# A change to a kernel

A Trainium2 kernel in raw Bass. Each change is traced through the code before it is run; then its result is given, and at the end why.

## The inputs

From the reference program:

~~~python
D_MODEL = 1024
BATCH = 1
SEQ = 512
DEPTH = 1
CHUNK = 64
MIX_WIDTH = D_MODEL
LRU_WIDTH = MIX_WIDTH // 2
ATT_WIDTH = MIX_WIDTH - LRU_WIDTH
LRU_BLOCKS = 8
LRU_BLOCK_W = LRU_WIDTH // LRU_BLOCKS
CONV_W = 4
LRU_C = 8.0
ATT_HEADS = 8
ATT_HEAD_DIM = ATT_WIDTH // ATT_HEADS
Q_BLOCK = 128
D_FF = -(-8 * D_MODEL // (3 * 256)) * 256
IN_COLS = 2 * LRU_WIDTH + 3 * ATT_WIDTH
EPS = 1e-6
GRID_W = 64
HEAD_DIM = 64
NA_HEADS = 8
NA_KH_MAX = 8
NA_KW = 16
NA_QBLK = 16
NA_BAND = 2 * NA_KW
NA_W = NA_HEADS * HEAD_DIM
GQA_HEADS = 8
GQA_KV_HEADS = 2
GQA_QBLK = 128
ROPE_THETA = 10000.0
GQA_Q_W = GQA_HEADS * HEAD_DIM
GQA_KV_W = GQA_KV_HEADS * HEAD_DIM
MEM_TOKENS = 256
MEM_HEADS = 4
MEM_HEAD_DIM = 128
MEM_W = MEM_HEADS * MEM_HEAD_DIM
N_BRANCH = 3
BRANCH_WIDTH = 512
GATE_W = N_BRANCH * D_MODEL
IN_W = 3 * NA_W + GQA_Q_W + 2 * GQA_KV_W + MEM_W + GATE_W
N_EXPERTS = 16
EC_CAPACITY_FACTOR = 2
D_FF_EXPERT = 1024
LN_EPS = 1e-5
RMS_EPS = 1e-6
NEG_INF = -1e30
def setup_inputs(seed=0):
    out = dict(first_inputs(seed))
    for name, value in second_inputs(seed + 1).items():
        if name != "x":
            out[name + "_2"] = value
    return out
def setup_inputs(seed=0):
    import zlib
    import numpy as np
    out = dict(_drawn_inputs(seed))
    spreads = {}
    factors = {'b_rg': 8.0,
     'b_ig': 8.0,
     'b_gate_2': 8.0,
     'na_rpb_2': 28.167,
     'gqa_q_gain_2': 8.0,
     'gqa_k_gain_2': 8.0,
     'ln2_b_2': 2.751}
    for name, (base, spread) in spreads.items():
        noise = np.random.default_rng([zlib.crc32(name.encode()), seed]).standard_normal(out[name].shape)
        drawn = base * np.exp(spread * noise) if base else spread * noise
        out[name] = __import__('jax').numpy.asarray(drawn.astype(out[name].dtype))
    for name, factor in factors.items():
        out[name] = (out[name] * factor).astype(out[name].dtype)
    return out
~~~

## The kernel

This version passes the check below. Parts that the changes do not touch are left out, as marked.

~~~python
from contextlib import ExitStack
import numpy as np
import concourse.bass as bass
from concourse import mybir
P = 128
S = 512
D = 1024
KT = D // P
TT = S // P
UC = 256
DFF = 2816
E = 16
CAP = 64
# ... lines 14 to 21 left out
ALPHA = 2.0 ** 0.25
# ... lines 23 to 28 left out
AX = mybir.AxisListType.X
C_ID, C_LT, C_NEG, C_NAM, C_ONE, C_TC = 0, 128, 256, 384, 480, 608
# ... lines 31 to 33 left out
V_GMIX, V_GFFN, V_CW, V_CB, V_BRG, V_BIG, V_LAM, V_GLRU, V_GATT, V_BG, V_GQ = 0, 8, 16, 32, 36, 40, 44, 48, 52, 56, 80
V_N = 80 + 128
V_GFIN = V_N
class Step:
    def __init__(self, kind, counts, after=None, kw=None, dst=None, src=None,
                 u=None, w=None, c0=0, K=KT, mode=None, evac=None, nt=S, row0=0, who=(), r0=0,
                 dh=None, dl=None, nf=0, T=TT, k0=0, cols=UC, scale=None, perm=False, f32=False, const=1.0, n0=0,
                 d=0, grow=None, rows=None,
                 att=None, h=0, half=0, n=0, hs=(), qt=(), nkt=(), a=None):
        self.kind, self.counts, self.after, self.kw, self.dst, self.src = kind, counts, after, kw, dst, src
        self.u, self.w, self.c0, self.K, self.mode, self.evac = u, w, c0, K, mode, evac
        self.nt, self.row0, self.who, self.r0 = nt, row0, who, r0
        self.dh, self.dl, self.nf, self.T, self.scale = dh, dl, nf, T, scale
        self.perm, self.f32, self.const, self.n0 = perm, f32, const, n0
        self.d, self.grow, self.rows = d, grow, rows
        self.k0, self.cols = k0, cols
        self.att, self.h, self.half, self.n, self.qt, self.nkt, self.a = att, h, half, n, qt, nkt, a
# ... lines 51 to 53 left out
    at = {}
    for st in plan:
        st.at = dict(at)
        for s, n in st.counts.items():
            at[s] = at.get(s, 0) + n
        st.end = dict(at)
    return at
def build(nc, x, w_in, w_out, w_ffn_in, w_ffn_out, mem, w_in2, w_memkv, w_branch, w_out2, w_router,
          w_gu, w_down, w_rg, w_ig, rows, rpb, vecs, consts, out):
    ctx = ExitStack()
    base = (nc.sbuf_base + 63) // 64 * 64
    def at(name, kb, shape, dt=F32):
        return nc.alloc_sbuf_tensor_at(name, shape, dt, offset=base + int(kb * 1024), align_bytes=32)
    def sem(name):
        return ctx.enter_context(nc.semaphore(name))
    XH = at("XH", 0, [P, KT, S], F32R)
    XL = at("XL", 16, [P, KT, S], F32R)
# ... lines 71 to 76 left out
    XN = at("XN", 64, [P, TT, D])
# ... lines 78 to 83 left out
    LI = at("LI", 88.5, [P, 4, S])
    YL_ = at("YL_", 80.5, [P, 4, S])
    SE = at("SE", 64, [P, 2, 2, S])
# ... lines 87 to 93 stand in the diff
    TMP = at("TMP", 189.5, [P, 4, S])
    VN = at("VN", 72, [P, TT, 512])
    GQT = at("GQT", 88, [P, TT, 512])
# ... lines 97 to 99 left out
    RAW = at("RAW", R0, [P, 2, KT * UC])
# ... lines 101 to 119 left out
    LNC = at("LNC", 180.9375, [P, 2, KT])
    GT = [at(f"GT{i}", kb, [P, 2, 2, S]) for i, kb in enumerate((72, 88, R0 + 40))]
    MG = at("MG", R0 + 48, [P, KT, S])
    X = at("X", 160.5, [P, TT, D])
    ONCE.update({n: [X[:, 2 * i + h, :] for h in range(2)] for i, n in enumerate(IN_X)})
    B48 = at("B48", 160.5, [P, 8, 8, 48])
    CST = at("CST", 176.5, [P, C_N1])
    VEC = at("VEC", 180, [P, V_N + KT])
    ST = at("ST", 181, [P, 128])
# ... lines 129 to 172 left out
    ps = [ctx.enter_context(nc.psum_tensor(f"bank{i}", [P, 512], F32)) for i in range(8)]
    LIN, SB, TR, PV = ps[0:3], ps[3:5], ps[5:7], ps[7]
    TXB = [TR[0], TR[1], SB[0], SB[1]]
    ident = CST[:, C_ID:C_ID + P]
    ROWS = CST[0:16, C_LT:C_LT + 256]
    wr_rows = CST[:, C_NEG:C_NEG + KT * E].rearrange("p (k e) -> p k e", e=E)
    TX8 = [TR[0], TR[1], SB[0], SB[1], LIN[1], LIN[2], LIN[0], TR[0]]
    ones = CST[:, C_ONE:C_ONE + P]
    def vec(c, n=1):
        return VEC[:, c:c + n]
# ... lines 183 to 189 stand in the diff
    consts_in, vec_in, mem_in, rows_in, b48_in, xre_in, out_in, bd_in, bd0, moe_in = (
        sem(n) for n in "consts_in vec_in mem_in rows_in b48_in xre_in out_in bd_in bd0 moe_in".split())
    xd = nc.dram_tensor("x_saved", (S, D), F32, kind="Internal").ap().rearrange("(t p) d -> p t d", p=P)
# ... lines 193 to 199 left out
    def wait(e, name, values, less=0):
        v = values.get(name, 0) - less
        if v > 0:
            e.wait_ge(s[name], v)
# ... lines 204 to 206 left out
    lin_of, prev_of = [], []
    def add(kind, counts, **kw):
        st = Step(kind, counts, **kw)
# ... lines 210 to 221 stand in the diff
            else:
                sh.append("act" if (r + len(units)) % 2 else "dve")
        counts = dict(w_hi=1, w_lo=1, res=nres, evA=sh.count("act"), evD=sh.count("dve"))
        if evac == "ffn":
            counts.update(act_hi=1, act_lo=1)
        if split:
            counts.update(res=split, evA=sh[:split].count("act"), evD=sh[:split].count("dve"))
        st = add("unit", counts, u=len(units), w=w, c0=c0, K=K, mode=mode, evac=evac, dst=dst, src=src,
                 nt=nt, row0=row0, who=sh, r0=len(results), k0=k0, cols=512 if mode == "wide" else UC, kw=kw)
        units.append(st)
        take_banks(st)
        st.now = range(split or nres)
        return st
    def rest(st, now=None):
# ... lines 236 to 243 left out
    def in_parts(*args, parts, **kw):
# ... lines 245 to 248 left out
    def take_banks(st):
        for r in range(len(st.who)):
            b = (len(results) if not lin_of else lin_of[-1] + 1) % (2 if narrow else 3)
            prev_of.append(max((i for i, c in enumerate(lin_of) if c == b), default=None))
            lin_of.append(b)
            results.append((st, r))
    def tx(src, dh, dl, nf, T, scale=None, perm=False, f32=False, const=1.0, **kw):
        st = add("tx", dict(tx_ps=nf, tx_hi=nf, tx_lo=0 if f32 else nf), src=src, dh=dh, dl=dl, nf=nf,
# ... lines 257 to 262 stand in the diff
    def attention(kind, heads, halves, fill, after):
        n = heads * halves
        mine = []
        narrow.append(True)
        def s_step(i):
            h, half = divmod(i, halves)
            if kind == "stick":
                half = halves - 1 - half
# ... lines 271 to 282 left out
        def x_step(i):
            add("X", dict(p=2), a=mine[i])
        def n_step(i):
            mine[i].norm = add("N", dict(rcp=1, pn=1), a=mine[i])
        def fill_step(i):
            for f in fill.get(i, ()):
                f()
        def t_step(i):
            add("T", dict(tr=1), a=mine[i])
# ... lines 292 to 298 stand in the diff
            for f, lag in turn:
                if f is fill_step or 0 <= i - lag < n:
                    f(i - lag)
        narrow.clear()
        return mine[-1].o
    win, win2 = w_in[0], w_in2[0]
# ... lines 305 to 309 left out
    rms(X, XN, D, ready=x_in)
    tx(XN, XH, XL, KT, TT, scale=V_GMIX, feeds="x", by_token=True)
# ... lines 312 to 347 left out
        st = add("lnorm", dict(res=1, evA=1, lrs=1), after=qkv[1], who=["act"], r0=len(results))
        take_banks(st)
    def out_half(j, h, unit=unit, **kw):
        return unit(w_out[0], 512 * j, 4, "wide", "accX", src=("xl", "ya")[h], row0=512 * h, part=h, **kw)
# ... lines 352 to 354 left out
    fill = {0: [q1[0]], 1: [q1[1]], 2: [k1[0]], 3: [lambda: keyed.append(k1[1]())], 4: [v1[0]],
            5: [lambda: qkv.append(v1[1]())],
            6: [lambda: add("lsquare", dict(ysq=1), after=qkv[1]), lambda: add("lsum", dict(ysm=1)), memk(0)],
            7: [lambda: add("lsplit", dict(yhi=4, ylo=4), after=qkv[1])], 8: [memk(1), norm_sum],
# ... lines 359 to 371 stand in the diff
        for k0 in (0, 4):
            for j in range(2):
                last = f0 + k0 + 4 >= 22 and j == 1
                made = unit(w_ffn_out[0], 512 * j, min(4, nf - k0), "wide", "accX", src="a", k0=k0,
                            row0=P * (f0 + k0), later=max(0, nf - k0 - 4), split=2 * last, lows_later=last)
                if last:
                    add("ahead", {}, u=len(units))
# ... lines 379 to 385 stand in the diff
        return (win2, 512 + UC * j, KT, "F", evac), dict(dst=lambda r: KTT[:, 2 * j + r, :], scale=1.0)
    def nav(j):
        return (win2, 1024 + UC * j, KT, "T", "copy"), dict(dst=lambda r: VN[:, 2 * r:2 * r + 2, UC * j:UC * j + UC])
    def gqm(j):
        return (win2, 2304 + UC * j, KT, "F", "scaled"), dict(dst=lambda r: QM[:, 2 * j + r, :], scale=float(P) ** -0.5)
# ... lines 391 to 394 left out
    def branch(g, j):
        return (w_branch[0, g], UC * j, 4, "F", "branch"), dict(src=f"y{g}", g=g, j=j)
    def whole(part):
        args, kw = part
        return unit(*args, **kw)
    def pieces_of(*parts):
        return [f for args, kw in parts for f in in_two(*args, **kw)]
    bands = []
# ... lines 403 to 409 stand in the diff
            bias = add("bias", {})
    kvu = [unit(win2, 2048, KT, "T", "copy", dst=lambda r: KVT[:, 2 * r:2 * r + 2, :], split=1)]
    def rope_tile(t):
        add("rope", dict(rope=1, rxn=1, rope_p=1), half=t, after=kvu[t // 2])
# ... lines 414 to 439 left out
    tx(GQT, QG, None, 4, TT, f32=True, const=0.125, loose=True)
# ... lines 441 to 464 left out
    for k0 in (0, 4):
# ... lines 466 to 471 left out
    total = number(plan)
    res_shares = []
    a = d = 0
    for st, r in results:
# ... lines 476 to 478 left out
    tx_free = []
    h = l = 0
    for st in txs:
# ... lines 482 to 507 left out
        bank = TR[b][:, :].rearrange("p (k q) -> p k q", k=2)
# ... lines 509 to 520 left out
    def evacuated(e, n):
        a, d = res_shares[n]
        if a:
            e.wait_ge(s["evA"], a)
        if d:
            e.wait_ge(s["evD"], d)
    def score_bank_free(e, a, j):
# ... lines 528 to 532 left out
        if q is not None:
            b = atts[q // 2]
            name = {"stick": "e_ab", "na": "mx"}.get(b.att)
            if name:
                e.wait_ge(s[name], b.at.get(name, 0) + q % 2 + 1)
            else:
                e.wait_ge(s["p"], q + 1)
    def shaped(st, bank):
        if st.mode == "F":
            return bank[:, :st.nt]
        if st.mode == "wide":
            return bank[:, :]
        return bank[:, :].rearrange("p (t c) -> p t c", t=2)
    def features(a):
        if a.att == "stick":
            q = slice(a.qt[0] * P, a.qt[0] * P + P)
            return PV[:, 0:P], YAH[:, a.h, q], YAL[:, a.h, q]
        hi, lo = (YH3, YL3) if a.att == "gqa" else (YH2, YL2)
        if a.att == "mem":
            q = slice(2 * a.half * P, 2 * a.half * P + 2 * P)
            return PV[:, 0:2 * P], hi[:, a.h, q], lo[:, a.h, q]
        if a.att == "gqa":
            q = slice(a.half * P, a.half * P + P)
# ... lines 556 to 561 stand in the diff
                RT[:, 2, :].rearrange("p (i h c) -> p i h c", i=2, h=10))
    def rotate(engine, link, t, two, i, factors, op):
        xn = rope_views()[0]
# ... lines 565 to 576 left out
    row1_ps, spread1, row_ps, spread, resid, whole = (sem(n) for n in "row1_ps spread1 row_ps spread resid whole".split())
    (used, oht, ssr, gth, xsc, su, hm, tp, hc, yh, yl, sct, acc) = (
        sem(n) for n in "used oht ssr gth xsc su hm tp hc yh yl sct acc".split())
# ... lines 580 to 591 left out
    def weight(n, f, wide=512):
# ... lines 593 to 600 left out
    ids, dup, rows_out, row7 = (sem(n) for n in "ids dup rows_out row7".split())
    S_STD, S_REC, S_MEAN, S_PART = (4, 5, 6, 7, 118, 42), (8, 9, 10, 11, 119, 43), (96, 98, 100, 102, 116, 40), (48, 60, 72, 84, 104, 16)
    def experts_sp(sp):
# ... lines 604 to 608 left out
        def load(n):
# ... lines 610 to 613 left out
            for h in range(2):
                if n == AFTER_LOGITS and h:
                    sp.wait_ge(s["lg2"], 1)
# ... lines 617 to 677 left out
            nc.gpsimd.tensor_tensor(X[:, t, :], X[:, t, :], LN2R[:, 1, :], ALU.add).then_inc(s["fnr"], 1)
        pool.wait_ge(s["ftn"], TT + 1)
        nc.gpsimd.tensor_tensor(ROW6[:, :], ROW6[:, :], LN2R[:, 1, :], ALU.add).then_inc(s["fnr"], 1)
# ... lines 681 to 689 left out
    def experts_act(act, chain):
        A = nc.scalar.activation
# ... lines 692 to 695 left out
        for k in range(0, KT, 2):
            act.wait_ge(s["xt_ps"], k + 1)
            A(X2T[:, k, :], TX8[k][:, :], ACT.Identity, scale=LNC[:, 0, k:k + 1],
              bias=LNC[:, 1, k:k + 1]).then_inc(s["xtA"], 1)
# ... lines 700 to 713 left out
        A(LTR[:, :], CST[:, C_LT:C_LT + P], ACT.Identity, scale=-1.0,
          bias=CST[:, C_ONE:C_ONE + 1]).then_inc(s["rtok"], 1)
# ... lines 716 to 727 left out
        def residual_rows(q):
            act.wait_ge(row1_ps, q + 1)
            A(LN1R[:, q // 2, 512 * (q % 2):512 * (q % 2) + 512], LIN[q % 2][:, :], ACT.Copy,
              scale=ALPHA).then_inc(spread1, 1)
# ... lines 732 to 734 left out
        def root(n):
            act.wait_ge(s["fms"], n + 1)
            A(ST[:, S_STD[n]:S_STD[n] + 1], ST[:, S_MEAN[n] + 1:S_MEAN[n] + 2], ACT.Sqrt,
              bias=CST[:, C_EPS5:C_EPS5 + 1]).then_inc(s["fsd"], 1)
# ... lines 739 to 742 left out
        def tokens(p, batches):
            for d in (2 * j + i for j in batches for i in range(2)):
                act.wait_ge(gth, KT * p + d + 1)
                bank = SB[d % 2][:, 0:QE * CAP]
                A(XS[p % 2][:, d, :, :], bank.rearrange("p (e c) -> p e c", e=QE), ACT.Identity,
                  scale=LNC[:, 0, d:d + 1], bias=LNC[:, 1, d:d + 1]).then_inc(xsc, 1)
# ... lines 749 to 761 left out
        for kind, g in todo:
# ... lines 763 to 800 left out
    def experts_dve(dve, chain):
        V, link = nc.vector, chain.link
# ... lines 803 to 826 left out
        V.tensor_reduce(THR[:, :], VMX[:, :], AX, ALU.min).then_inc(s["top"], 1)
# ... lines 828 to 833 left out
        V.tensor_tensor(CHO[:, 1], LGT[:, :, :], least, ALU.is_equal).then_inc(s["top"], 1)
# ... lines 835 to 845 left out
        def slot_columns(p):
# ... lines 847 to 849 left out
            for e in range(2):
                half = slice(CAP * e, CAP * e + CAP)
# ... lines 852 to 911 left out
        for idx, (kind, x) in enumerate(todo):
# ... lines 913 to 965 left out
        T = nc.tensor
# ... lines 967 to 1144 left out
        for n, (kind, x, c) in enumerate(order):
# ... lines 1146 to 1219 left out
    def _(sp):
        for t in range(TT):
            sp.dma_start(X[:, t, :], xv[t]).then_inc(x_in[t], 16)
        for st in plan:
            if st.kind == "unit":
# ... lines 1225 to 1229 left out
                dst = RAW[:, u % 2, :K * st.cols].rearrange("p (k c) -> p k c", c=st.cols)
# ... lines 1231 to 1246 left out
    def _(pool):
# ... lines 1248 to 1266 left out
        for st in plan:
# ... lines 1268 to 1276 left out
            elif st.kind == "band":
                wait(pool, "evA", st.at)
                wait(pool, "evD", st.at)
                cols = slice(256 * st.half, 256 * st.half + 256)
# ... lines 1281 to 1315 left out
    def _(act):
        chain = Chain(act, "act_chain")
        link = chain.link
        A = nc.scalar.activation
# ... lines 1320 to 1323 left out
        eps6, eps5, one = CST[:, C_EPS6:C_EPS6 + 1], CST[:, C_EPS5:C_EPS5 + 1], CST[:, C_ONE:C_ONE + 1]
# ... lines 1325 to 1337 left out
        def evacuate(st, now):
# ... lines 1339 to 1344 left out
            for r in now.now:
                n, who = st.r0 + r, st.who[r]
                bank = LIN[lin_of[n]]
                if st.evac == "ffn" and r == 1:
                    act.wait_ge(s["evD"], res_shares[n][1])
# ... lines 1350 to 1356 left out
                elif st.evac == "gate":
                    wait(act, "evD", now.at)
                    ins = A(gate_home(st.kw["g"], st.kw["j"])[:, r, :], bank[:, :], ACT.Tanh, scale=0.5,
                            bias=vec(V_BG + 8 * st.kw["g"] + 2 * st.kw["j"] + r))
# ... lines 1361 to 1379 left out
        def exponentials(a):
            n = a.n
            if n >= 2:
                act.wait_ge(s["tr"], n - 1)
                wait(act, "rcp", a.at, 1)
            for j in range(2):
                nk = a.nkt[j] * P
                act.wait_ge(s["mx"], a.at.get("mx", 0) + j + 1)
# ... lines 1388 to 1391 left out
        for st in plan:
            k = st.kind
            if k == "unit":
                split_hi(st.u + 1)
                evacuate(st, st)
            elif k == "rest":
                evacuate(st.a, st)
# ... lines 1399 to 1405 stand in the diff
                    A(dst, src, ACT.Copy, scale=scale).then_inc(s["tx_hi"], 1)
                    if "by_token" in st.kw and f == KT // 2 - 1:
                        half = slice(KT // 2 * UC, KT * UC)
                        A(WH[:, 0, half], RAW[:, 0, half], ACT.Copy).then_inc(s["w_hi"], 1)
            elif k == "rms" and "ready" in st.kw:
                for t in range(TT):
# ... lines 1412 to 1415 left out
                    A(ST[:, 4 + t:5 + t], ST[:, t:t + 1], ACT.Sqrt, scale=1.0 / st.d, bias=eps6).then_inc(s["sd"], 1)
                split_hi(0)
                act.wait_ge(vec_in, 16)
            elif k == "rms":
# ... lines 1420 to 1422 left out
                for t in range(TT):
                    wait(act, "evD", st.at, TT - 1 - t)
# ... lines 1425 to 1427 left out
                    A(ST[:, 4 + t:5 + t], ST[:, t:t + 1], ACT.Sqrt, scale=1.0 / st.d, bias=eps6).then_inc(s["sd"], 1)
            elif k == "ln":
                for t in range(TT):
                    act.wait_ge(s["ms"], st.at.get("ms", 0) + t + 1)
                    A(ST[:, 4 + t:5 + t], ST[:, 97 + 2 * t:98 + 2 * t], ACT.Sqrt,
                      bias=CST[:, C_EPS5:C_EPS5 + 1]).then_inc(s["sd"], 1)
                    if t < TT - 1:
                        act.wait_ge(s["rc"], st.at.get("rc", 0) + t + 1)
                        A(X[:, t, :], X[:, t, :], ACT.Identity, scale=ST[:, 8 + t:9 + t],
                          bias=ST[:, 12 + t:13 + t]).then_inc(s["t1A"], 1)
                    if t < EARLY:
                        act.wait_ge(s["t1A"], t + 1)
                        A(X2H[:, t, :], X[:, t, :], ACT.Copy).then_inc(s["x2h"], 1)
            elif k == "ahead":
                split_hi(st.u)
            elif k == "lgate":
                for c in range(4):
                    for w, dst in enumerate((LR, LI)):
                        act.wait_ge(s["gmm"], 2 * c + w + 1)
                        A(dst[:, c, :], (SB, TR)[c % 2][w][:, :], ACT.Sigmoid,
                          bias=vec((V_BRG, V_BIG)[w] + c)).then_inc(s["sig"], 1)
            elif k == "lprep":
# ... lines 1450 to 1452 left out
                A(ST[:, 32:36], ST[:, 32:36], ACT.Ln, bias=one).then_inc(s["lexp"], 1)
# ... lines 1454 to 1462 left out
            elif k == "lroot":
                wait(act, "evA", st.after.end)
                wait(act, "evD", st.after.end)
                A(LG[:, :, :], LG[:, :, :], ACT.Gelu_apprx_tanh).then_inc(s["lsq"], 1)
                act.wait_ge(s["lm2"], 1)
                A(LTH[:, :, :], LTH[:, :, :], ACT.Sqrt).then_inc(s["lsq"], 1)
            elif k == "lsquare":
                act.wait_ge(s["lrec"], 1)
                wait(act, "res", st.after.end)
                A(YSQ[:, :, :], YL_[:, :, :], ACT.Square).then_inc(s["ysq"], 1)
            elif k == "lnorm":
                act.wait_ge(s["res"], st.r0 + 1)
                A(ST[:, 32:36], LIN[lin_of[st.r0]][:, 0:TT], ACT.Sqrt, scale=1.0 / 512, bias=eps6).then_inc(s["evA"], 1)
                act.preload_act_table_set("sigmoid_and_others")
            elif k == "lsplit":
                wait(act, "res", st.after.end)
                for c in range(4):
                    A(XH[:, c, :], YL_[:, c, :], ACT.Copy, scale=vec(V_GLRU + c)).then_inc(s["yhi"], 1)
            elif k == "rope":
                act.wait_ge(s["rms_q"], st.half + 1)
                A(ST[:, 114:124], ST[:, 104:114], ACT.Sqrt, bias=eps6).then_inc(s["rsd_q"], 1)
# ... lines 1484 to 1489 left out
            elif k == "C":
                act.wait_ge(s["tr"], st.a.n + 1)
                if st.a.n:
                    act.wait_ge(s["pv"], st.a.n)
                for o, i in pieces(st.a, 0):
# ... lines 1495 to 1506 stand in the diff
                act.wait_ge(s["pv"], st.a.n + 1)
                if st.a.att == "mem":
                    wait(act, "res", b0_last.end)
                A(hi, src, ACT.Copy).then_inc(s["ohi"], 1)
            elif k == "msplit":
                wait(act, "evD", st.at)
                wait(act, "res", st.at)
                for f in range(st.n0, st.n0 + st.n):
                    A(XH[:, f, :], MG[:, f, :], ACT.Copy, scale=0.5).then_inc(s["ms_hi"], 1)
        experts_act(act, chain)
    @block.vector
    def _(dve):
        chain = Chain(dve, "dve_chain")
        link = chain.link
        V = nc.vector
# ... lines 1522 to 1535 left out
        def evacuate(st, now):
            for r in now.now:
# ... lines 1538 to 1544 left out
                if st.evac == "ffn":
                    f = st.kw["f"]
                    dve.wait_ge(s["evA"], res_shares[n][0])
                    V.tensor_tensor(FP[:, f % 2, :], bank[:, :], FG[:, f % 2, :], ALU.mult).then_inc(s["evD"], 1)
                    dve.wait_ge(s["evD"], res_shares[n][1])
# ... lines 1550 to 1552 left out
                elif st.evac == "accX":
                    dve.wait_ge(s["evD"], st.at["evD"])
                    if "part" in st.kw:
                        dve.wait_ge(s["rat" if st.kw["part"] else "lrs"], 1)
                        c = 32 + 4 * st.kw["part"] + r
                        V.scalar_tensor_tensor(xs, shaped(st, bank), ST[:, c:c + 1], xs, ALU.mult,
                                               ALU.add).then_inc(s["evD"], 1)
                        continue
                    V.tensor_tensor(xs, shaped(st, bank), xs, ALU.add).then_inc(s["evD"], 1)
                    if st.u >= last_mix.u - 1:
                        dve.wait_ge(s["evD"], res_shares[n][1])
                        c = 48 + 12 * r + 6 * (st is last_mix)
                        link(V.bn_stats(ST[:, c:c + 6], xs))
                    if st is last_mix:
                        V.bn_aggr(ST[:, 96 + 2 * r:98 + 2 * r], ST[:, 48 + 12 * r:60 + 12 * r].rearrange(
# ... lines 1568 to 1573 stand in the diff
                elif st.evac == "branch":
                    dve.wait_ge(s["evA"], now.at["evA"])
                    m, g = MG[:, 2 * st.kw["j"] + r, :], gate_home(st.kw["g"], st.kw["j"])[:, r, :]
                    if st.kw["g"] == 0:
                        V.scalar_tensor_tensor(m, g, 1.0, bank[:, :], ALU.add, ALU.mult).then_inc(s["evD"], 1)
                    else:
                        link(V.scalar_tensor_tensor(g, g, 1.0, bank[:, :], ALU.add, ALU.mult))
                        V.tensor_tensor(m, m, g, ALU.add).then_inc(s["evD"], 1)
                else:
                    V.tensor_copy(st.dst(r), shaped(st, bank)).then_inc(s["evD"], 1)
        def deviation(t):
            dve.wait_ge(s["sd"], ln1.at.get("sd", 0) + t + 1)
# ... lines 1586 to 1610 left out
        def maxima(a):
            n, v = a.n, [0, 0]
            for i in range(0 if a.att == "na" else 2, 3):
                for j in range(2):
# ... lines 1615 to 1631 left out
                    else:
                        V.tensor_reduce(ST[:, 16 + c:17 + c], src, AX, ALU.max, negate=True).then_inc(s["mx"], 1)
                        continue
                    v[j] = chain.sign(ins)
        def output(a):
            n = a.n
            src, hi, lo = features(a)
            dve.wait_ge(s["ohi"], a.o.end["ohi"])
# ... lines 1640 to 1645 stand in the diff
            n = st.a.n
            c = 2 * (n % 2)
            dve.wait_ge(s["p"], 2 * n + 2)
            wait(dve, "pn", st.at, 1)
            V.reciprocal(ST[:, 24 + c:26 + c], ST[:, 20 + c:22 + c]).then_inc(s["rcp"], 1)
        def rope(st):
            H = 10
            xn, t12, _ = rope_views()
            wait(dve, "evA", st.after.end)
            wait(dve, "evD", st.after.end)
# ... lines 1656 to 1676 left out
        for st in plan:
            k = st.kind
            if k == "unit":
                if not st.kw.get("lows_later"):
# ... lines 1681 to 1683 left out
                evacuate(st.a, st)
            elif k == "N":
                reciprocals(st)
# ... lines 1687 to 1693 stand in the diff
                        ins = V.tensor_tensor(lo, src, hi, ALU.subtract)
                    else:
                        ins = V.scalar_tensor_tensor(lo, src, vec(st.scale + f), hi, ALU.mult, ALU.subtract)
                    ins.then_inc(s["tx_lo"], 1)
                    if "by_token" in st.kw and f == KT // 2 - 1:
                        half = slice(KT // 2 * UC, KT * UC)
# ... lines 1700 to 1702 left out
            elif k == "rms" and "ready" in st.kw:
                for t in range(TT):
# ... lines 1705 to 1707 left out
                    V.tensor_scalar(XN[:, t, :], X[:, t, :], ST[:, 8 + t:9 + t], None, ALU.mult).then_inc(s["nrm"], 1)
# ... lines 1709 to 1711 left out
            elif k == "rms":
                if st is fin:
                    dve.wait_ge(gfin_in, 16)
                for t in range(TT):
# ... lines 1716 to 1719 left out
                    V.tensor_scalar(st.dst[:, t, :], st.src[:, t, :], r, None, ALU.mult).then_inc(s["nrm"], 1)
            elif k == "grow":
                dve.wait_ge(rows_in, 16)
                for t in range(TT):
                    V.tensor_tensor(X[:, t, :], XN[:, t, :], GFIN[:, :], ALU.mult).then_inc(s["grown"], 1)
            elif k == "ln":
                wait(dve, "evD", st.at)
                dve.wait_ge(s["sd"], st.end["sd"])
                link(V.reciprocal(ST[:, 11:12], ST[:, 7:8]))
                V.tensor_scalar(X[:, TT - 1, :], X[:, TT - 1, :], ST[:, 102:103], ST[:, 11:12],
                                ALU.subtract, ALU.mult).then_inc(s["t1D"], 1)
# ... lines 1731 to 1733 left out
                V.tensor_copy(WR[:, :, 0:E], wr_rows).then_inc(s["wrp"], 1)
                dve.wait_ge(lnc_in, 32)
            elif k == "conv":
                wait(dve, "evA", st.after.end)
                wait(dve, "evD", st.after.end)
# ... lines 1739 to 1776 left out
                link(V.tensor_tensor(YSQ[:, 0:2, :], YSQ[:, 0:2, :], YSQ[:, 2:4, :], ALU.add))
                V.tensor_tensor(YSQ[:, 0, :], YSQ[:, 0, :], YSQ[:, 1, :], ALU.add).then_inc(s["ysm"], 1)
            elif k == "lnorm":
# ... lines 1780 to 1788 stand in the diff
                for c in range(4):
                    dve.wait_ge(s["yhi"], c + 1)
                    V.scalar_tensor_tensor(XL[:, c, :], YL_[:, c, :], vec(V_GLRU + c), XH[:, c, :].bitcast(F32),
# ... lines 1792 to 1794 left out
            elif k == "S" and st.att != "stick":
                maxima(st)
            elif k == "C" and st.counts["ptD"]:
                dve.wait_ge(s["tr"], st.a.n + 1)
                if st.a.n:
                    dve.wait_ge(s["pv"], st.a.n)
# ... lines 1801 to 1807 left out
            elif k == "msplit":
                for f in range(st.n0, st.n0 + st.n):
                    wait(dve, "ms_hi", st.at, st.n0 - f - 1)
                    V.scalar_tensor_tensor(XL[:, f, :], MG[:, f, :], 0.5, XH[:, f, :].bitcast(F32),
                                           ALU.mult, ALU.subtract).then_inc(s["ms_lo"], 1)
        experts_dve(dve, chain)
    @block.tensor
    def _(pe):
        T = nc.tensor
        pe.wait_ge(consts_in, 32)
        def product(st, now):
# ... lines 1819 to 1828 left out
            if st.src == "ya":
                wait(pe, "o", stick_last.end)
# ... lines 1831 to 1833 left out
            fresh = plan[i0 - 1] if i0 else None
            if fresh is not None and fresh.kind == "tx" and fresh.kw.get("feeds") == st.src:
                step_by = (s["tx_lo"], fresh.at.get("tx_lo", 0) + 1, fresh.kw.get("k0", 0))
            else:
                step_by = None
# ... lines 1839 to 1842 left out
            else:
                wait(pe, "tx_lo", fresh.at)
            if st.u >= mix_first:
                wait(pe, "ms_lo", st.at, st.kw["later"])
            waited = set()
            def tile_there(k):
                if step_by and k not in waited and k >= step_by[2]:
                    waited.add(k)
                    pe.wait_ge(step_by[0], step_by[1] + k - step_by[2])
            for r in now.now:
# ... lines 1853 to 1858 stand in the diff
                        if st.u == 0 and k == KT // 2:
                            pe.wait_ge(s["w_lo"], 1)
                        tile_there(k)
                        hi, lo = XHs[:, k, :st.nt], XLs[:, k, :st.nt]
                        T.matmul(bank[:, :st.nt], wh[:, k, c], hi, start=k == 0, stop=False)
                        T.matmul(bank[:, :st.nt], wh[:, k, c], lo, start=False, stop=False)
                        ins = T.matmul(bank[:, :st.nt], wl[:, k, c], hi, start=False, stop=k == st.K - 1)
                elif st.mode == "wide":
                    t = slice(r * P, r * P + P)
                    for k in range(st.K):
                        tile_there(st.k0 + k)
                        hi, lo = XHs[:, st.k0 + k, t], XLs[:, st.k0 + k, t]
# ... lines 1871 to 1886 left out
        def qk(a, j):
# ... lines 1888 to 1896 left out
            if a.att == "gqa":
                return QG[b:b + 64, h2, qc], KG[b:b + 64, h // 4, :]
            return QM[:, h, qc], MKT[:, h, :]
        def scores(a, j):
            q, kk = qk(a, j)
            o = score_bank(a, j)[:, 0:a.nkt[j] * P]
            if a.att == "na":
# ... lines 1904 to 1913 stand in the diff
                return VT[:, kt, 64 * h:64 * h + 64]
            if a.att == "na":
                return VB[:, a.qt[j], kt, 64 * h:64 * h + 64]
            if a.att == "gqa":
                return KVT[:, kt, 128 + 64 * (h // 4):192 + 64 * (h // 4)]
            return MV[:, kt, P * h:P * h + P]
        for st in plan:
# ... lines 1921 to 1925 left out
            elif k == "tx":
# ... lines 1927 to 1938 left out
                wait(pe, "rope", st.at)
                wait(pe, "rope_p", st.at)
                banks_idle(st)
# ... lines 1942 to 1960 stand in the diff
                pe.wait_ge(s["conv"], 2)
                banks_idle(st)
                for c in range(4):
# ... lines 1964 to 1968 left out
            elif k == "lnorm":
                pe.wait_ge(s["ysm"], 1)
                bank_free(pe, st, st.r0)
                for t in range(TT):
# ... lines 1973 to 1981 stand in the diff
                wait(pe, "tx_hi", st.keyed.end)
                for name in ("sig", "tx_hi", "tx_lo"):
# ... lines 1984 to 1986 left out
            elif k == "T":
                pe.wait_ge(s["p"], 2 * st.a.n + 2)
                if st.a.att != "stick":
                    pe.wait_ge(s["pn"], st.a.norm.end["pn"])
                banks_idle(st)
                for j in range(2):
                    for kt in range(st.a.nkt[j]):
                        c = (kt % 2) * 256 + j * P
                        ins = T.transpose(TR[kt // 2][:, c:c + P], PB[:, st.a.n % 2, j, kt * P:kt * P + P], ident)
                ins.then_inc(s["tr"], 1)
            elif k == "O":
                a = st.a
                for name in ("band0", "band1", "evA", "evD"):
# ... lines 2000 to 2005 stand in the diff
                    if a.att == "mem":
                        ins = T.matmul(PV[:, 0:2 * P], values(a, 0, kt), PT[:, kt, 0:2 * P], start=first, stop=last)
                        continue
# ... lines 2009 to 2016 stand in the diff
def _constants():
    c = np.zeros((P, C_N), np.float32)
# ... lines 2019 to 2033 left out
    for at, f in ((C_COS, np.cos), (C_SIN, np.sin)):
# ... lines 2035 to 2037 left out
def kernel(**inputs):
# ... lines 2039 to 2041 left out
    def cols(v):
# ... lines 2043 to 2057 left out
    args = {k: nc.dram_tensor(k, v.shape, F32, kind="ExternalInput").ap() for k, v in arrays.items()}
    args["out"] = nc.dram_tensor("out", (1, S, D), F32, kind="ExternalOutput").ap()
    build(nc, **args)
    return _run(nc, [arrays], core_ids=[0]).results[0]["out"]
~~~

## The check

Each version is built for the chip and then run in the instruction-level simulator with its race detector on. The run must end, and the outputs must be finite and agree with the reference within bounds. A version can fail by a data race, a semaphore race, a deadlock, NaN or inf, wrong values, a read of memory that it has not written, or a refusal by the build. The simulator fills memory that was never written with NaN and refuses most reads of bytes that still belong to an earlier tile.

## Change 1, to the kernel above

~~~diff
--- before.py
+++ after.py
@@ -87,7 +87,8 @@
     SK = at("SK", 72, [P, 2, 2, S])
     SC = at("SC", 201.5, [P, 2, S + 1])
     MSK = at("MSK", 205.5625, [P, S])
-    SQ = at("SQ", 80, [P, P])
+    SQ = at("SQ", 185.5, [P, 2, P])
+    SQA = at("SQA", 186.5, [P, TT, P])
     YAL = at("YAL", 88.5, [P, 4, S], F32R)
     YH2 = at("YH2", 64, [P, 4, S], F32R)
     YL2 = at("YL2", 80, [P, 4, S], F32R)
@@ -183,7 +184,7 @@
     raw_in = [sem(f"raw_in{i}") for i in range(2)]
     names = """w_hi w_lo res evA evD act_hi act_lo tx_ps tx_hi tx_lo ms sd rc nrm conv gmm sig ysm w0_hi w0_lo
                lexp lgl lt lm2 lsq lin lrec ysq yhi ylo grown qk mx e_ab p tr ptA ptD pv o rope rxn rope_p
-               ms_hi ms_lo saved band0 band1 x2h x2l lgp lgs afp af top ixp rtok cols colg rcp pn ohi t1A t1D wrp xt_ps xtA xtD lgc lg2 sq ass rat lrs asq arc fms fsd fnr ftn""".split()
+               ms_hi ms_lo saved band0 band1 x2h x2l lgp lgs afp af top ixp rtok cols colg rcp pn ohi t1A t1D wrp xt_ps xtA xtD lgc lg2 sq ass rat lrs sqa arc fms fsd fnr ftn""".split()
     names.extend(["rms_q", "rsd_q"])
     s = {n: sem(n) for n in names}
     x_in = [sem(f"x_in{t}") for t in range(TT)]
@@ -210,12 +211,12 @@
         plan.append(st)
         return st
     def unit(w, c0, K, mode, evac, dst=None, src="x", nt=S, row0=0, k0=0, split=0, **kw):
-        nres = {"F": 2, "T": nt // 256, "wide": TT}[mode]
+        nres = {"F": 2, "T": nt // 256, "wide": nt // P}[mode]
         sh = []
         for r in range(nres):
             if evac == "ffn":
                 sh.append("act" if r == 0 else "dve")
-            elif evac in ("accX", "mixX", "branch"):
+            elif evac in ("accX", "mixX", "branch", "onto"):
                 sh.append("dve")
             elif evac in ("gate", "naq", "scaled"):
                 sh.append("act")
@@ -257,6 +258,12 @@
                  T=T, scale=scale, perm=perm, f32=f32, const=const, n0=len(txs), kw=kw)
         txs.extend([st] * nf)
         return st
+    def tx_bank(st, f):
+        if "six" not in st.kw:
+            return TXB[(st.n0 + f) % 4]
+        return (*TXB, PV, LIN[st.kw["six"]])[f % 6]
+    def tx_before(st, f):
+        return st.n0 + f - (6 if "six" in st.kw else 4)
     def rms(src, dst, d, grow=None, **kw):
         return add("rms", dict(sd=TT, rc=TT, nrm=TT), src=src, dst=dst, d=d, grow=grow, kw=kw)
     atts = []
@@ -292,7 +299,8 @@
         def c_step(i):
             mine[i].c = add("C", dict(ptA=1, ptD=int(mine[i].nkt[1] > 2)), a=mine[i])
         def o_step(i):
-            mine[i].o = add("O", dict(pv=1, o=1, ohi=1, sq=int(kind == "stick")), a=mine[i])
+            mine[i].o = add("O", dict(pv=1, o=1, ohi=1, sq=int(kind == "stick"),
+                                                sqa=int(kind == "stick" and mine[i].h > 0)), a=mine[i])
         turn = (((s_step, 0), (w_step, 0), (t_step, 1), (c_step, 1), (o_step, 2), (fill_step, 0)) if kind == "stick" else
                 ((s_step, 0), (o_step, 3), (t_step, 2), (c_step, 2), (x_step, 0), (n_step, 1), (fill_step, 0)))
         for i in range(n + max(lag for _, lag in turn)):
@@ -359,13 +367,16 @@
             **dict(zip((9, 10, 12, 13, 14, 15, 16, 17),
                        ([f] for j in range(2) for f in out_half(j, 0, in_parts, parts=TT))))}
     stick_last = attention("stick", 4, 4, fill, lambda i: qkv[i // 8])
-    add("asum", dict(ass=1, asq=1, arc=1, rat=1), after=stick_last)
     add("gains", {})
-    for j in range(2):
-        out_half(j, 1)
+    ya = [f for j in range(2) for f in out_half(j, 1, in_parts, parts=TT)]
+    add("asum", dict(arc=1, rat=1), after=stick_last)
+    ya[0]()
+    add("token_sums", dict(ass=1))
+    for f in ya[1:]:
+        f()
     rms(X, XN, D, after=plan[-1])
     memv(0)()
-    tx(XN, XH, XL, KT, TT, scale=V_GFFN, feeds="x")
+    tx(XN, XH, XL, KT, TT, scale=V_GFFN, feeds="x", six=(lin_of[-1] + 2) % 3)
     for f0, nf in ((0, 8), (8, 8), (16, 6)):
         for f in range(f0, f0 + nf):
             unit(w_ffn_in[0], P * f, KT, "F", "ffn", f=f - f0)
@@ -379,7 +390,7 @@
                     rest(made)
     fin = rms(X, XN, D, after=plan[-1], out=True)
     mem_last = memv(1)()
-    txx = tx(XN, XH, XL, KT, TT, scale=V_GFIN, feeds="x")
+    tx(XN, XH, XL, KT, TT, scale=V_GFIN, feeds="x", six=lin_of[-1], after=mem_last)
     def naq(j):
         return (win2, UC * j, KT, "F", "naq"), dict(dst=lambda r: QT[:, 2 * j + r, :])
     def nak(j, evac="copy"):
@@ -403,7 +414,8 @@
     def na_band():
         bands.append(add("band", {f"band{len(bands) // 4}": 16 * 4}, half=len(bands) // 4, h=len(bands) % 4))
     for j in range(2):
-        unit(win2, 1536 + UC * j, KT, "T", "copy", dst=lambda r, j=j: GQT[:, 2 * r:2 * r + 2, UC * j:UC * j + UC])
+        half = unit(win2, 1536, 4, "wide", "onto" if j else "copy", dst=lambda r: GQT[:, r, :], k0=4 * j, row0=512 * j,
+                    base=half if j else None)
         if j == 0:
             add("grow", dict(grown=TT))
             save = add("save", dict(saved=16))
@@ -556,6 +568,8 @@
             return PV[:, 0:P], hi[:, a.h, q], lo[:, a.h, q]
         hi, lo = (v[:, a.h, :].rearrange("p (r b c) -> p b c r", r=8, b=4)[:, a.half] for v in (hi, lo))
         return PV[:, 0:P].rearrange("p (c r) -> p c r", c=16), hi, lo
+    def square_home(a):
+        return SQA[:, a.qt[0], :] if a.h == 0 else SQ[:, a.n % 2, :]
     def rope_views():
         return (RT[:, 0, :].rearrange("p (h c) -> p h c", h=10),
                 RT[:, 1, :].rearrange("p (i h c) -> p i h c", i=2, h=10),
@@ -1399,7 +1413,7 @@
             elif k == "tx":
                 for f in range(st.nf):
                     act.wait_ge(s["tx_ps"], st.n0 + f + 1)
-                    src, dst = TXB[(st.n0 + f) % 4][:, :st.T * P], st.dh[:, f, :]
+                    src, dst = tx_bank(st, f)[:, :st.T * P], st.dh[:, f, :]
                     if "by_token" in st.kw:
                         src = ps[f][:, :]
                     scale = st.const if st.scale is None else vec(st.scale + f)
@@ -1495,12 +1509,14 @@
                     ins = A(o, i, ACT.Copy)
                 ins.then_inc(s["ptA"], 1)
             elif k == "asum":
-                act.wait_ge(s["asq"], 1)
-                A(ST[:, 36:40], ST[:, 124:128], ACT.Sqrt, scale=1.0 / 512, bias=eps6).then_inc(s["arc"], 1)
+                act.wait_ge(s["ass"], 1)
+                A(ST[:, 36:40], PV[:, 256:256 + TT], ACT.Sqrt, scale=1.0 / 512, bias=eps6).then_inc(s["arc"], 1)
             elif k == "O" and st.a.att == "stick":
                 src, hi, _ = features(st.a)
                 act.wait_ge(s["pv"], st.a.n + 1)
-                A(SQ[:, :], src, ACT.Square).then_inc(s["sq"], 1)
+                if st.a.n >= 6:
+                    act.wait_ge(s["sqa"], st.a.n - 5)
+                A(square_home(st.a), src, ACT.Square).then_inc(s["sq"], 1)
                 A(hi, src, ACT.Copy, scale=vec(V_GATT + st.a.h)).then_inc(s["ohi"], 1)
             elif k == "O":
                 src, hi, _ = features(st.a)
@@ -1568,6 +1584,9 @@
                             "p (i c) -> p i c", i=2)).then_inc(s["ms"], 1)
                         if r < TT - 1:
                             deviation(r)
+                elif st.evac == "onto":
+                    evacuated(dve, st.kw["base"].r0 + r)
+                    V.tensor_tensor(st.dst(r), shaped(st, bank), st.dst(r), ALU.add).then_inc(s["evD"], 1)
                 elif st.evac == "mixX":
                     dve.wait_ge(xre_in, 16)
                     V.scalar_tensor_tensor(xs, xs, ALPHA, shaped(st, bank), ALU.mult, ALU.add).then_inc(s["evD"], 1)
@@ -1640,6 +1659,12 @@
             if a.att == "stick":
                 V.scalar_tensor_tensor(lo, src, vec(V_GATT + a.h), hi.bitcast(F32), ALU.mult,
                                        ALU.subtract).then_inc(s["o"], 1)
+                if a.h:
+                    dve.wait_ge(s["sq"], n + 1)
+                    if n > 4:
+                        dve.wait_ge(s["sqa"], n - 4)
+                    total = SQA[:, a.qt[0], :]
+                    V.tensor_tensor(total, total, square_home(a), ALU.add).then_inc(s["sqa"], 1)
                 return
             V.tensor_tensor(lo, src, hi.bitcast(F32), ALU.subtract).then_inc(s["o"], 1)
         def reciprocals(st):
@@ -1687,7 +1712,7 @@
             elif k == "tx" and not st.f32:
                 for f in range(st.nf):
                     dve.wait_ge(s["tx_hi"], tx_free[st.n0 + f][0])
-                    src, hi, lo = TXB[(st.n0 + f) % 4][:, :st.T * P], st.dh[:, f, :].bitcast(F32), st.dl[:, f, :]
+                    src, hi, lo = tx_bank(st, f)[:, :st.T * P], st.dh[:, f, :].bitcast(F32), st.dl[:, f, :]
                     if "by_token" in st.kw:
                         src = ps[f][:, :]
                     if st.scale is None:
@@ -1780,9 +1805,6 @@
                 wait(dve, "evA", st.end)
                 V.reciprocal(ST[:, 32:36], ST[:, 32:36]).then_inc(s["lrs"], 1)
             elif k == "asum":
-                dve.wait_ge(s["ass"], 1)
-                V.tensor_reduce(ST[:, 124:128], PV[:, 256:272].rearrange("p (h t) -> p t h", h=4), AX,
-                                ALU.add).then_inc(s["asq"], 1)
                 dve.wait_ge(s["arc"], 1)
                 V.reciprocal(ST[:, 36:40], ST[:, 36:40]).then_inc(s["rat"], 1)
             elif k == "lsplit":
@@ -1853,6 +1875,8 @@
                 n = st.r0 + r
                 bank = LIN[lin_of[n]]
                 bank_free(pe, now, n)
+                if step_by and fresh.kw.get("six") == lin_of[n]:
+                    tile_there(5)
                 if st.mode == "F":
                     c = slice(P * r, P * r + P)
                     for k in range(st.K):
@@ -1904,10 +1928,6 @@
                 o = o.rearrange("p (r c) -> p r c", r=8)
             score_bank_free(pe, a, j)
             T.matmul(o, q, kk, start=True, stop=True).then_inc(s["qk"], 1)
-        def square_sum(a):
-            c = 256 + 4 * a.h + a.qt[0]
-            pe.wait_ge(s["sq"], a.n + 1)
-            return T.matmul(PV[:, c:c + 1], SQ[:, :], ones[:, 0:1], start=True, stop=True)
         def values(a, j, kt):
             h = a.hs[j]
             if a.att == "stick":
@@ -1942,19 +1962,21 @@
                 wait(pe, "p", st.at)
                 wait(pe, "e_ab", st.at)
                 for f in range(st.nf):
-                    n = st.n0 + f
-                    if f >= 4:
-                        hi, lo = tx_free[n - 4]
+                    bank = tx_bank(st, f)
+                    if tx_before(st, f) >= st.n0:
+                        hi, lo = tx_free[tx_before(st, f)]
                         pe.wait_ge(s["tx_hi"], hi)
                         if lo:
                             pe.wait_ge(s["tx_lo"], lo)
+                    if f == 5 and "after" in st.kw:
+                        evacuated(pe, st.kw["after"].r0)
                     for t in range(st.T):
                         q = slice(t * P, t * P + P)
                         if "twice" in st.kw:
-                            for half in (TXB[n % 4][0:64, q], TXB[n % 4][64:P, q]):
+                            for half in (bank[0:64, q], bank[64:P, q]):
                                 ins = T.matmul(half, st.src[:, t, f * 64:f * 64 + 64], ident, start=True, stop=True)
                             continue
-                        ins = T.transpose(TXB[n % 4][:, q], st.src[:, t, f * P:f * P + P], ident)
+                        ins = T.transpose(bank[:, q], st.src[:, t, f * P:f * P + P], ident)
                     ins.then_inc(s["tx_ps"], 1)
             elif k == "lgate":
                 pe.wait_ge(bd_in, 64)
@@ -1973,9 +1995,11 @@
                     ins = T.matmul(LIN[lin_of[st.r0]][:, t:t + 1], YSQ[:, 0, t * P:t * P + P], ones[:, 0:1],
                                    start=True, stop=True)
                 ins.then_inc(s["res"], 1)
-            elif k == "asum":
-                wait(pe, "o", st.at)
-                square_sum(atts[15]).then_inc(s["ass"], 1)
+            elif k == "token_sums":
+                wait(pe, "sqa", st.at)
+                for t in range(TT):
+                    ins = T.matmul(PV[:, 256 + t:257 + t], SQA[:, t, :], ones[:, 0:1], start=True, stop=True)
+                ins.then_inc(s["ass"], 1)
             elif k == "S":
                 wait(pe, "evA", st.keyed.end)
                 wait(pe, "evD", st.keyed.end)
@@ -2000,6 +2024,7 @@
                     wait(pe, name, a.after.end)
                 wait(pe, "ptA", a.c.end)
                 wait(pe, "ptD", a.c.end)
+                wait(pe, "sq", st.at)
                 wait(pe, "o", st.at)
                 for kt in range(a.nkt[0]):
                     first, last = kt == 0, kt == a.nkt[0] - 1
@@ -2009,8 +2034,6 @@
                     for j in range(2):
                         ins = T.matmul(PV[64 * j:64 * j + 64, 0:P], values(a, j, kt), PT[:, kt, j * P:j * P + P],
                                        start=first, stop=last)
-                if a.att == "stick" and a.n:
-                    ins = square_sum(atts[a.n - 1])
                 ins.then_inc(s["pv"], 1)
         experts_pe(pe)
     ctx.close()
~~~

### Trace

1. The hunks in order.
 - SQ: from 80 KiB `[P, P]` to 185.5 KiB `[P, 2, P]`. New SQA at 186.5, `[P, TT, P]`.
 - Semaphore `asq` out, `sqa` in.
 - `unit`: wide result count becomes `nt // P`; evac "onto" goes to DVE.
 - New `tx_bank`, `tx_before`: six-bank rotation over TXB, PV and one LIN bank.
 - `o_step`: `sqa` count for stick with h > 0.
 - Order after stick: `asum`, first part of `ya`, `token_sums`, rest. FFN tx gets `six`.
 - Final tx gets `six=lin_of[-1], after=mem_last`; name `txx` dropped.
 - GQT: two T units become two K=4 wide units, the second added onto the first.
 - `square_home`; ACT tx source; ACT asum reads PV; ACT square target and `sqa` wait.
 - DVE "onto"; DVE running total; DVE tx source; DVE asum without its reduce.
 - PE: `tile_there(5)`; `square_sum` removed; tx loop; `token_sums`; O waits `sq`.

2. Space. SQ is 2·128·4 = 1024 B, 185.5 to 186.5. SQA is 4·128·4 = 2048 B, 186.5 to 188.5. ST begins at 181 and takes 512 B, so it ends at 181.5; TMP begins at 189.5. No printed buffer lies in 185.5–188.5. Some buffer declarations are left out, so whether another tenant is live there during the stick phase cannot be read.

3. Do ACT and DVE keep the SQ and SQA slots apart? Stick has 16 steps, n = 0..15, h = n // 4, q tile 3,2,1,0 within each head group. For n = 0..3 ACT writes SQA[qt] directly. For n = 4 it writes SQ[0], for n = 5 SQ[1]. At n = 6 it rewrites SQ[0] after `act.wait_ge(s["sqa"], st.a.n - 5)`, i.e. 1, which is the add of n = 4. At n = 15 it waits for 10, the add of n = 13, the last reader of SQ[1]. Closed.

4. Is the running total ordered? DVE at n = 4 waits `sq` ≥ 5, so the square of n = 0 in SQA[3] and that of n = 4 in SQ[0] have landed. At n = 8 it waits `sqa` ≥ 4, which covers the add of n = 4 into the same SQA[3]. The Trainium skill says that DVE's drain does not make a same-engine read-after-write safe; here the semaphore wait `dve.wait_ge(s["sqa"], n - 4)` supplies the order. At n = 15 it waits for 11, and the total ends at 12. Closed.

5. Does PE overwrite PV while ACT squares it? The removed `square_sum` carried the `sq` wait. The O step now has `wait(pe, "sq", st.at)`: at n = 5 this is 5, so squares 0..4 are complete. `wait(pe, "o", st.at)` covers DVE's read, and that read follows `ohi`. For later attentions the value is 16. No reader of PV is left unordered.

6. The new asum can deadlock if PE needs something behind it. ACT blocks at `act.wait_ge(s["ass"], 1)`; DVE blocks at `arc`. PE must first run `ya[0]`'s product, then `token_sums`. For `ya[0]` PE needs: `o` of all 16 steps (DVE, earlier in the plan), a free LIN bank (earlier evacuations), and the split weights. ACT's unit branch does `split_hi(st.u + 1)`, so the high part belongs to the preceding unit, started at fill 14. DVE's split call is in a left-out line; `lows_later` and the separate split of unit 0 in the first tx match the same one-ahead scheme. On that reading PE proceeds.
 - `token_sums` waits `sqa` = 12, then `ass`, `arc`, `rat` follow. DVE's evacuation of `ya[0]`, which waits `rat`, stands after asum in DVE's order. No cycle appears.

7. Are the values the same? `token_sums` multiplies SQA[:, t, :] (features by tokens, summed over four groups) by a column of ones: 128 tokens into PV column 256 + t. Four columns with `start=True` clear written-bits but not data, as the Trainium skill states for `first_mm`, and nothing accumulates afterwards. ACT reads `PV[:, 256:256 + TT]` into ST 36..39; the consumer uses column 32 + 4 + r. This agrees with the removed reduce over h.

8. `rms(X, XN, D, after=plan[-1])` now follows a "rest". ACT waits `evD` less TT − 1 − t: the last four increments are r = 0..3 of j = 1, in token order. Closed by the in-order parts.

9. First six-bank tx, n0 = 8. Banks by f: TR0, TR1, SB0, SB1, PV, LIN[six], TR0, TR1. For f = 6 `tx_before` gives n0 + 0, for f = 7 n0 + 1, so both wait for the right earlier tile. PV's last reader is the asum square root; it precedes `rat`, the accumulation, rms, and thus this tx. LIN[six] with six = last + 2 mod 3 is the bank of the result before memv(0)'s, if memv has one result; then that is the last `ya` result, read before the rms finished. `after=mem_last` with `evacuated(pe, st.kw["after"].r0)` is consistent with one result per memv (nt 256, mode T), though memv itself is left out.
 - The next F unit's r = 1 lands in that bank; r = 0 has already waited for all eight tiles. Safe.

10. Second six-bank tx takes the bank of memv(1)'s own result, and at f = 5 PE waits for its evacuation before the transpose. ACT and DVE reach that evacuation before the tx step, so there is no cycle.
 - The first unit after it is the wide GQT unit with 4 results: banks last+1, last+2, last+3 = six, last+1. With k0 = 0 and K = 4 it waits only for tiles 0..3. Does r = 2 overwrite tile 5 in PSUM before it is read? `if step_by and fresh.kw.get("six") == lin_of[n]: tile_there(5)` waits `tx_lo` start + 1 + 5, so DVE's low part, and ACT's high part before it, are done. Closed.

11. Second GQT unit: k0 = 4, rows 512..1023. Its predecessor in the plan is the save step, not a tx, so `step_by` is None; the `tx_lo` fallback for that case is in left-out lines and likely counts all eight tiles. RAW use is 4·512 = 2048 columns, the slot's KT·UC = 2048.

12. "onto" at DVE: `evacuated(dve, st.kw["base"].r0 + r)` waits for both engines' shares up to the base result, then adds a PSUM bank to GQT[:, r, :]; one PSUM input and one SBUF input are legal. `dst` has shape [P, 512], matching `bank[:, :]`. The halves of K sum to the full product. GQT keeps its place and layout.

13. Names: `asq` and `square_sum` have no remaining printed use, nor has `txx`. The local `total` in `output` does not touch the outer one. The wide count is 512 // 128 = 4 = TT, so old wide units are unchanged.

14. Weighing. No printed line gives a fault. Open points are the hidden tenant of 185.5–188.5 and the hidden low-split lines. The riskiest new access is the wide unit's matmul into the bank that still holds transposed tile 5; `tile_there(5)` closes it. The forecast is a pass.

Verdict before the run: it passes the check (chance of passing: 77 in 100).

### Result

The version passed the check. It also gave the right result on a Trainium2 chip.

## Why change 1 passed

A near version failed with a data race:

~~~text
PsumBankConflict: PSUM bank conflict (core 0): PE WRITE(bank2) and the earlier Activation READ(bank2) both use PSUM bank 2, partitions 0-31, and nothing orders them: the earlier instruction is Activation instruction #311 and engine PE is only synchronized with Activation instructions through #309.
Prior Instruction I-1832 : ACT Activation wait:S[tx_ps]>=30 out=[dt.float32r@XH_49_set+2560:[[4096, 128], [1, 512]]] in=[dt.float32@bank2_set:[[512, 128], [1, 512]], 0, dt.float32@VEC_126_set+213:[[216, 128], [1, 1]], 0] func=ActivationFunctionType.Copy  update:S[tx_hi]++1
[cut]
~~~

From that version to this one:

~~~diff
--- before.py
+++ after.py
@@ -262,5 +262,5 @@
         if "six" not in st.kw:
             return TXB[(st.n0 + f) % 4]
-        return (*TXB, PV, LIN[(st.kw["six"] + 2) % 3])[f % 6]
+        return (*TXB, PV, LIN[st.kw["six"]])[f % 6]
     def tx_before(st, f):
         return st.n0 + f - (6 if "six" in st.kw else 4)
@@ -377,5 +377,5 @@
     rms(X, XN, D, after=plan[-1])
     memv(0)()
-    tx(XN, XH, XL, KT, TT, scale=V_GFFN, feeds="x", six=lin_of[-1])
+    tx(XN, XH, XL, KT, TT, scale=V_GFFN, feeds="x", six=(lin_of[-1] + 2) % 3)
     for f0, nf in ((0, 8), (8, 8), (16, 6)):
         for f in range(f0, f0 + nf):
@@ -391,5 +391,5 @@
     fin = rms(X, XN, D, after=plan[-1], out=True)
     mem_last = memv(1)()
-    tx(XN, XH, XL, KT, TT, scale=V_GFIN, feeds="x", six=lin_of[-1])
+    tx(XN, XH, XL, KT, TT, scale=V_GFIN, feeds="x", six=lin_of[-1], after=mem_last)
     def naq(j):
         return (win2, UC * j, KT, "F", "naq"), dict(dst=lambda r: QT[:, 2 * j + r, :])
@@ -1876,4 +1876,6 @@
                 bank = LIN[lin_of[n]]
                 bank_free(pe, now, n)
+                if step_by and fresh.kw.get("six") == lin_of[n]:
+                    tile_there(5)
                 if st.mode == "F":
                     c = slice(P * r, P * r + P)
@@ -1967,4 +1969,6 @@
                         if lo:
                             pe.wait_ge(s["tx_lo"], lo)
+                    if f == 5 and "after" in st.kw:
+                        evacuated(pe, st.kw["after"].r0)
                     for t in range(st.T):
                         q = slice(t * P, t * P + P)
~~~

The bank loan to the final `tx` is the weakest place. Tile 5 of the six-bank rotation sits in a LIN bank while the next unit, the first GQT half, begins with `K=4` and waits for tiles 0 to 3 only.

The near version's message shows the fault. `XH_49_set+2560` is 5·512, tile 5. `VEC_126_set+213` is `V_GFIN` 208 plus 5, so this is the final `tx`. Activation still reads `bank2`, and PE is synchronised only through #309, not #311; if the copies are consecutive, #309 is tile 3. The PE instruction is cut from the message; likely it is the wide unit's r = 1, since that version lent `(lin_of[-1] + 2) % 3`.

Here the loan is `lin_of[-1]`, reached at r = 2, and `tile_there(5)` waits for `tx_lo` at start + 6. DVE's low part itself waits for that tile's `tx_hi`, so both readers are done. The loan now takes `mem_last`'s own bank, which `evacuated(pe, st.kw["after"].r0)` guards before the transpose.

The deciding rule is the message's: unordered accesses by two engines to one bank and the same partitions conflict. The PSUM page agrees, by bank and 32-partition quadrant. The near version on a chip: not run.

The trace in hindsight. The forecast was right, and step 10 decided it: r = 2 meets the lent bank and `tile_there(5)` closes it. The near version left the same read of tile 5 open, there likely against r = 1.

Step 9 is false at "n0 = 8": the near message waits `tx_ps` >= 30 at f = 5, so the final `tx` starts at 24 and the FFN one, eight tiles earlier, at 16. Step 11 is false at "Its predecessor in the plan is the save step": `bias = add("bias", {})` follows it. Neither changes a conclusion.

Step 2 (185.5–188.5 KiB), step 6 (low splits), step 9 (memv's single result) and step 11 (the `tx_lo` fallback) rested on left-out lines. The passes in simulator and on chip settle the first two doubts for this run.

To carry over. When a matmul bank is lent to a transpose, find the first later result that lands in that bank and check that its waits cover the lent tile's readers, especially where that unit multiplies only some of the tiles.
